# A change to a kernel

A Trainium2 kernel in raw Bass for eight cores. Each change is traced through the code before it is run; then its result is given, and at the end why.

## The inputs

From the reference program:

~~~python
D_MODEL = 1024
BATCH = 4
SEQ = 8192
DEPTH = 1
Q_BLOCK = 128
EPS = 1e-6
FOX_WIDTH = D_MODEL // 2
FOX_HEAD_DIM = 64
FOX_HEADS = FOX_WIDTH // FOX_HEAD_DIM
S5_WIDTH = D_MODEL // 2
S5_GROUP = 16
S5_GROUPS = S5_WIDTH // S5_GROUP
S5_STATE = 64
DT_MIN = 1e-3
DT_MAX = 1e-1
PROJ_SIZES = (FOX_WIDTH, FOX_WIDTH, FOX_WIDTH, FOX_HEADS, FOX_WIDTH,
              S5_WIDTH, S5_WIDTH,
              D_MODEL, D_MODEL)
PROJ_WIDTH = sum(PROJ_SIZES)
def setup_inputs(seed: int = 0) -> dict:
    key = jax.random.key(seed)
    ks = jax.random.split(key, 24)
    D, L, G, P, Cg = D_MODEL, DEPTH, S5_GROUPS, S5_STATE, S5_GROUP
    f32 = jnp.float32
    def nrm(k, shape, fan_in, s=1.0):
        return s * jax.random.normal(k, shape, f32) * fan_in ** -0.5
    x = jax.random.normal(ks[0], (BATCH, SEQ, D), f32)
    c = jax.random.normal(ks[1], (BATCH, D), f32)
    w_ada = nrm(ks[2], (L, D, 3 * D), D, 0.3)
    b_ada = 0.02 * jax.random.normal(ks[3], (L, 3 * D), f32)
    g_norm = 1.0 + 0.05 * jax.random.normal(ks[4], (L, D), f32)
    w_in = nrm(ks[5], (L, D, PROJ_WIDTH), D)
    b_f = 3.0 + 0.5 * jax.random.normal(ks[6], (L, FOX_HEADS), f32)
    n_idx = jnp.arange(P, dtype=f32)
    a_re = -0.5 + 0.01 * jax.random.normal(ks[7], (L, G, P), f32)
    a_im = jnp.broadcast_to(math.pi * n_idx, (L, G, P)) + 0.01 * jax.random.normal(ks[8], (L, G, P), f32)
    log_dt = jax.random.uniform(ks[9], (L, G), f32, math.log(DT_MIN), math.log(DT_MAX))
    b_re = nrm(ks[10], (L, G, P, Cg), 2 * Cg)
    b_im = nrm(ks[11], (L, G, P, Cg), 2 * Cg)
    c_re = nrm(ks[12], (L, G, Cg, P), 2 * P)
    c_im = nrm(ks[13], (L, G, Cg, P), 2 * P)
    d_skip = jax.random.normal(ks[14], (L, S5_WIDTH), f32)
    w_glu = nrm(ks[15], (L, S5_WIDTH, S5_WIDTH), S5_WIDTH)
    b_glu = 0.02 * jax.random.normal(ks[16], (L, S5_WIDTH), f32)
    w_up_a = nrm(ks[17], (L, FOX_WIDTH, D), FOX_WIDTH)
    w_up_b = nrm(ks[18], (L, S5_WIDTH, D), S5_WIDTH)
    w_out = nrm(ks[19], (L, D, D), D)
    g_final = 1.0 + 0.05 * jax.random.normal(ks[20], (D,), f32)
    return {"x": x, "c": c, "w_ada": w_ada, "b_ada": b_ada, "g_norm": g_norm,
            "w_in": w_in, "b_f": b_f, "a_re": a_re, "a_im": a_im, "log_dt": log_dt,
            "b_re": b_re, "b_im": b_im, "c_re": c_re, "c_im": c_im, "d_skip": d_skip,
            "w_glu": w_glu, "b_glu": b_glu, "w_up_a": w_up_a, "w_up_b": w_up_b,
            "w_out": w_out, "g_final": g_final}
~~~

## The kernel

This version passes the check below. Parts that the changes do not touch are left out, as marked.

~~~python
import math
import numpy as np
import ml_dtypes
from contextlib import ExitStack
import concourse.bass as bass
import concourse.mybir as mybir
from concourse.bass_utils import run_bass_kernel_spmd
F32 = mybir.dt.float32
BF16 = mybir.dt.bfloat16
I32 = mybir.dt.int32
AF = mybir.ActivationFunctionType
ALU = mybir.AluOpType
# ... lines 13 to 20 left out
NCH = 8
ORD = (6, 7, 5, 4, 3, 2, 1, 0)
NS = 16
# ... lines 24 to 30 left out
        self.sem = sem
# ... lines 32 to 36 left out
def build(NB=8):
    nc = bass.Bass("TRN2", target_bir_lowering=False)
    K = Ctx()
    K.nc = nc
# ... lines 41 to 44 left out
    K.x = din("x", [T, D])
    K.cT = din("cT", [128, 8])
    K.w_ada = din("w_ada", [D, 3 * D])
    K.bada_col = din("bada_col", [128, 24])
    K.bgate_rep = din("bgate_rep", [128, D])
    K.gn_col = din("gn_col", [128, 8])
    K.w_in = din("w_in", [D, PW])
    K.bf_rep = din("bf_rep", [128, 32])
    K.w_glu = din("w_glu", [512, 512])
    K.bglu_col = din("bglu_col", [128, 4])
    K.w_up_a = din("w_up_a", [512, D])
    K.w_up_b = din("w_up_b", [512, D])
    K.w_out = din("w_out", [D, D])
    K.gfin_rep = din("gfin_rep", [128, D])
    K.s5_lam = din("s5_lam", [32, 2, 2, 64])
    K.s5_ldt = din("s5_ldt", [128, 32])
    K.s5_b = din("s5_b", [128, 32, 16])
    K.s5_bs = din("s5_bs", [128, 32, 16])
    K.s5_c = din("s5_c", [512, 2, 2, 64])
    K.s5_d = din("s5_d", [128, 32])
    K.ident_b = din("ident_b", [128, 128], BF16)
    K.ident_f = din("ident_f", [128, 128])
    K.perm_in = din("perm_b", [128, 128], BF16)
    K.tri_in = din("tri_f", [128, 128])
    K.msk_in = din("msk_b", [128, 128], BF16)
    K.tmask = din("tmask", [128, 128])
    K.pid = din("pid", [128, 128])
    K.nvec = din("nvec", [128, 512])
    K.ones_in = din("ones_rows", [3, T], BF16)
    K.first_in = din("first", [128, 2])
    K.out = nc.dram_tensor("out", [T // 2, D], F32, kind="ExternalOutput").ap()
    K.hT_d = dscr("hT_d", [NCH, 128, 8, 512], BF16)
    K.K_d = dscr("K_d", [8, KR, T], BF16)
    K.Q_d = dscr("Q_d", [8, KR, T // 2], BF16)
    K.V_d = dscr("V_d", [8, 128, 64, 65], BF16)
    K.yaT_d = dscr("yaT_d", [NCH, 128, 4, 512], BF16)
    K.U_d = dscr("U_d", [2, 2, 32, 16, 8, 256], BF16)
    K.M_d = dscr("M_d", [32, 128, 10, 128], BF16)
    K.tab_d = dscr("tab_d", [32, 128, 2, 512], BF16)
    K.y_d = dscr("y_d", [8, 512, 512], BF16)
    K.wo_d = dscr("wo_d", [128, 8, D], BF16)
    with ExitStack() as es:
        K.sem = lambda name: es.enter_context(nc.semaphore(name))
        def sb(name, shape, dt=F32, stack=es):
            return stack.enter_context(nc.sbuf_tensor(name, list(shape), dt))
        def ps(name, shape, dt=F32, stack=es):
            return stack.enter_context(nc.psum_tensor(name, list(shape), dt))
        K.sb = sb
        K.ps = ps
        K.cst = sb("cst", [128, 4])
        K.id_b = sb("id_b", [128, 128], BF16)
        K.id_f = sb("id_f", [128, 128])
        K.perm = sb("perm", [128, 128], BF16)
        K.tri = sb("tri", [128, 128])
        K.msk = sb("msk", [128, 128], BF16)
        K.ones_f = sb("ones_f", [128, 128])
        K.first = sb("first_s", [128, 2])
        K.modc = sb("modc", [128, 16])
        K.acol = sb("acol", [128, 8])
        K.phi = sb("phi", [128, 32])
        K.mag16 = sb("mag16", [128, 32])
        K.w32 = sb("w32", [128, 8, 256])
        K.scr = sb("s5_scr", [128, 1280])
        K.cc = [sb(f"s5_C{i}T", [128, 32, 16]) for i in range(2)]
# ... lines 109 to 111 left out
        K.Kc = [kv[0:KR, i * 1024:(i + 1) * 1024] for i in range(NKV)]
        K.Vc = [vv[:, i * 520:(i + 1) * 520].rearrange("p (t e) -> p t e", t=8) for i in range(NKV)]
        K.Qb = [qv[i // 2][0:KR, (i % 2) * 512:(i % 2) * 512 + 512] for i in range(3)]
        K.s_kv = [K.sem(f"a_kv{i}") for i in range(NKV)]
        K.s_q = [K.sem(f"a_q{i}") for i in range(3)]
# ... lines 117 to 120 left out
NE = 25
NKV = 4
def front_plan():
    W = Ctx()
    W.blocks = []
    for s in range(NS):
        units = [(kind, s, i) for kind in ("Vu" if s == NS - 1 else "uV") for i in range(4)]
        if 1 <= s <= 4:
            units.insert(4, ("G", s, s - 1))
        units += [(kind, s, i) for kind in ("K",) + (("Q",) if s % 2 else ()) for i in range(4)]
        W.blocks.append(units)
    W.uses = [key for units in W.blocks for key in units]
    W.at = {key: i for i, key in enumerate(W.uses)}
    W.by, W.na, W.nd = {}, [], []
    a = d = 0
    turn = 0
    for key in W.uses:
        if key[0] == "G":
            W.by[key] = "D"
        elif key[1] == 0:
            W.by[key] = "A"
        else:
            W.by[key] = "AAD"[turn % 3]
            turn += 1
        a += W.by[key] == "A"
        d += W.by[key] == "D"
        W.na.append(a)
        W.nd.append(d)
    n = len(W.uses)
    W.pe, W.act, W.dve, W.sp = [[[] for _ in range(n)] for _ in range(4)]
    def first(s):
        return W.at[W.blocks[s][0]]
    squares = [None, first(0), first(1) + 3, first(2), first(3) + 1, first(3) + 13] + [first(s - 2) + 8 for s in range(6, NS)]
    turns = [None, (7, 9, 10, 11), (11, 12, 14, 15), (8, 9, 10, 11), (9, 11, 12, 14)] + [(4, 6, 7, 9)] * (NS - 5)
    for s in range(1, NS):
# ... lines 156 to 162 stand in the diff
            (W.dve if k % 2 else W.act)[t + 1].append(("turned", s, k))
    for g in range(32):
        t = 15 + (9 * g) // 2
        W.dve[t].append(("P", g))
        W.dve[t + 1].append(("Q", g))
        W.pe[t + 4].append(("m", g))
        W.act[t + 5].append(("m", g))
        W.dve[t + 5].append(("m", g))
        W.sp[t + 6].append(("m", g))
    for b in range(16):
        t = 161 + 4 * b
        W.dve[t].append(("t", b))
        W.act[t + 2].append(("t", b))
        W.sp[t + 3].append(("t", b))
    for sl in range(4):
        W.pe[sl + 10].append(("c", sl))
        W.dve[sl + 11].append(("c", sl))
    for q in range(4):
        t = W.at[("G", q + 1, q)]
        if q < 3:
            W.sp[t + 1].append(("wa", q + 1))
        t = first(5) + 12 * q
        W.sp[t - 10].append(("wi", q))
        W.dve[t].append(("wo", q))
        W.sp[t + 1].append(("wo", q))
    for ch in range(NCH):
# ... lines 189 to 196 stand in the diff
    W.sp[W.at[("K", NS - 1, 2)]].append(("first",))
    for half in range(2):
        for fc in range(4):
            W.sp[W.at[("u", 8 * half + 7, fc)] + 1].append(("u", half, fc))
    return W
def front(K):
    nc = K.nc
    pe, act, dve, pool, sp = nc.tensor, nc.scalar, nc.vector, nc.gpsimd, nc.sync
    W = front_plan()
    blocks, uses, at, by = W.blocks, W.uses, W.at, W.by
    NPF = 3
    XT = (2, 3, 0, 1)
    with ExitStack() as st:
        def sb(name, shape, dt=F32):
            return K.sb(name, shape, dt, st)
        def ps(name, shape, dt=F32):
            return K.ps(name, shape, dt, st)
        uT = sb("p_uT", [128, 4, 16, 256], BF16)
        wk = sb("wk", [128, 8, 512], BF16)
        wu = sb("wu", [128, 8, 512], BF16)
        wv = sb("wv", [128, 8, 512], BF16)
        wq = sb("wq", [128, 8, 512], BF16)
        wf = sb("wf", [128, 8, 8], BF16)
        xt = sb("p_x", [128, 4, D])
        hn = [sb(f"p_hn{i}", [128, 4, D], BF16) for i in range(2)]
        hT = [sb(f"p_hT{i}", [128, 8, 512], BF16) for i in range(2)]
        Ks = [sb(f"p_K{i}", [128, 4, 512], BF16) for i in range(2)]
        Qs = sb("p_Q", [128, 4, 512], BF16)
        Vs = [sb(f"p_V{i}", [128, 8, 4, 65], BF16) for i in range(2)]
        ss = [sb(f"p_ss{i}", [128, 4]) for i in range(2)]
        rstd = [sb(f"p_rstd{i}", [128, 4]) for i in range(2)]
        bf_s = sb("p_bf", [128, 8, 4])
        lg = [sb(f"p_lg{i}", [128, 8, 2, 4]) for i in range(2)]
        Tt = sb("p_Tt", [128, 8, 2, 4])
        PS_ = sb("p_pairs", [128, 8, 4])
# ... lines 232 to 235 left out
        R = [sb(f"p_R{i}", [64, 3, 128], BF16) for i in range(2)]
        RN = [sb(f"p_RN{i}", [64, 3, 128], BF16) for i in range(2)]
        cT_s = sb("cT_s", [128, 8])
        bada_s = sb("bada_s", [128, 24])
        gn_s = sb("gn_s", [128, 8])
        gate_bc = sb("gate_bc", [128, D])
        bg_s = sb("bg_s", [128, 256])
        w32, scr = K.w32, K.scr
        ada = [uT[:, i].rearrange("p e n -> p (e n)").bitcast(F32) for i in range(4)]
        ada += [w[:].rearrange("p k n -> p (k n)").bitcast(F32) for w in (hT[1], wq, wk)] + [w32[:].rearrange("p k n -> p (k n)")]
        mod_row = [w[0:1].rearrange("p f n -> p (f n)").bitcast(F32) for w in Ks]
        ar, ai, dt_, zr, zi = [sb("s5_" + n, [128, 32]) for n in ("ar", "ai", "dt", "zr", "zi")]
        th, sh, am1r, am1i, rl2, kr, ki, tq = [sb(f"s5_sm{i}", [128, 32]) for i in range(8)]
        smi = sb("s5_smi", [128, 32], I32)
        big = sb("s5_big", [128, 9, NE * 32])
        ZR, ZI, MAG, SN, CS, w1, w2, ALR, ALI = [big[:, i].rearrange("p (k g) -> p k g", k=NE) for i in range(9)]
        wi = gate_bc[:, 0:NE * 32].bitcast(I32).rearrange("p (k g) -> p k g", k=NE)
        CAt = big[:, 0, 0:17 * 32].rearrange("p (k g) -> p k g", k=17)
        CBt = big[:, 1, 0:17 * 32].rearrange("p (k g) -> p k g", k=17)
        big1 = big[:].rearrange("p i n -> p (i n)")
        cTrep = big1[:, 1600:2624].rearrange("p (k n) -> p k n", k=8)
        wo16 = big1[:, 1600:2624].bitcast(BF16).rearrange("p (k n) -> p k n", k=8)
        tk = big1[:, 0:1024].rearrange("p (g n) -> p g n", g=2)
        rr = big1[:, 1024:2048].rearrange("p (g n) -> p g n", g=2)
        ra = big1[:, 2048:3072].rearrange("p (g n) -> p g n", g=2)
        tcs = [big1[:, 3072 + 1024 * i:4096 + 1024 * i].bitcast(BF16).rearrange("p (g c n) -> p g c n", g=2, c=2) for i in range(2)]
        nv = sb("tab_nv", [128, 512])
        sgn = sb("s5_sgn", [128, 1])
        Bn = sb("s5_Bn", [128, 32, 16])
        Bs = sb("s5_Bs", [128, 32, 16])
        P3 = [sb(f"s5_P{i}", [128, 3, 16, 8], BF16) for i in range(2)]
        Q17 = [sb(f"s5_Q{i}", [128, 17, 16], BF16) for i in range(2)]
        c_in = scr[:, 0:1024].rearrange("p (s n) -> p s n", s=4)
        lam_in = scr[0:32, 1024:1280]
        u1, u2 = scr[:, 0:384], scr[:, 384:768]
        CrT, CiT = K.cc
        Dcol = sb("s5_Dcol", [128, 32])
# ... lines 273 to 279 stand in the diff
        pmd = ps("s5_psd", [128, 256])
        misc = ps("p_misc", [128, 512])
        pmq = pma[:, 0:256]
        prow = [PF[0][0:1], PF[1][0:1], PF[2][0:1], misc[0:1]]
        ptb = pma[:, 256:384].bitcast(BF16).rearrange("p (d q) -> p d q", d=2)
        pfg = misc[:, 0:32].rearrange("p (t h) -> p t h", t=4)
        pcum, ptot = misc[:, 32:96], misc[:, 96:160]
        pgt = misc[0:64, 160:288]
        s_idb = K.sem("f_id_b")
        s_dt = K.sem("f_s5_in_dt")
        s_fst = K.sem("f_first")
        s_cst = K.sem("f_const")
        s_s5a = K.sem("f_s5_in_lam_c")
        s_s5b = K.sem("f_s5_in_rest")
        s_cin = K.sem("f_s5_in_c")
        s_small = K.sem("f_small")
        s_ones = K.sem("f_ones")
        s_bf = K.sem("f_bf")
        s_cT = K.sem("f_cT")
        s_adw = [K.sem(f"f_ada_w{i}") for i in range(8)]
        s_ada = K.sem("f_ada")
        s_row = K.sem("f_row")
        s_g1 = K.sem("p_G_copied")
        s_col = K.sem("f_col")
        s_mod = K.sem("f_mod")
        s_tp = K.sem("f_tp")
        s_tpc = K.sem("f_tp_copied")
        s_arg = K.sem("f_act_arg")
        s_fun = K.sem("f_act_fun")
        s_crep = K.sem("f_crep")
        s_w32 = K.sem("f_w32")
        s_bg = K.sem("f_bg")
        s_gate = K.sem("f_gate_bc")
        s_wo = K.sem("f_wo_mul")
        s_wos = K.sem("f_wo_st")
        s_PQ = K.sem("f_PQ")
# ... lines 316 to 322 stand in the diff
        s_wu, s_wv, s_wk, s_wq = [K.sem("f_w" + n) for n in "uvkq"]
        s_x = [K.sem(f"p_x{i}") for i in range(4)]
        s_xq = [K.sem(f"p_x_pool{i}") for i in range(4)]
        s_sq = K.sem("p_sq")
        s_cst0 = K.sem("f_cst")
        s_sr = K.sem("p_root")
        s_rs = K.sem("p_rstd")
        s_hnp = K.sem("p_hn_pool")
        s_hnd = K.sem("p_hn_dve")
        s_tr = K.sem("p_tr")
        s_hTa = K.sem("p_hT_act")
        s_hTd = K.sem("p_hT_dve")
        s_pf = K.sem("p_pf")
        s_pfa = K.sem("p_pf_act")
        s_pfd = K.sem("p_pf_dve")
        s_one = K.sem("p_V_ones")
        s_f = K.sem("p_f")
        s_lg = K.sem("p_lg")
        s_lf = K.sem("p_lg_act")
        s_cum = K.sem("p_cum")
        s_G = K.sem("p_G")
        s_gt = K.sem("p_G_turned")
        s_R = K.sem("p_rows")
        s_rst = [K.sem(f"p_rows_st{i}") for i in range(2)]
        s_hst = K.sem("p_hT_st")
        s_kst = [K.sem(f"p_K_st{i}") for i in range(2)]
        s_vst = [K.sem(f"p_V_st{i}") for i in range(2)]
        s_qst = K.sem("p_Q_st")
        s_uh = [K.sem(f"p_u_st{i}") for i in range(4)]
        s_v = K.sem("f_dve")
        def evicted(engine, key):
            i = at[key]
            if by[key] == "A":
                engine.wait_ge(s_pfa, W.na[i])
            else:
                engine.wait_ge(s_pfd, W.nd[i])
# ... lines 359 to 364 stand in the diff
                sp.wait_ge(s_vst[i], 16 * 8)
# ... lines 366 to 371 stand in the diff
                pool.wait_ge(s_tst[i], 16 * 8)
            for fc in range(4):
                pool.wait_ge(s_uh[fc], 64)
# ... lines 375 to 380 stand in the diff
                sp.wait_ge(s_ones, 256)
                sp.wait_ge(s_wo, 4)
                sp.wait_ge(s_PQ, 64)
                sp.wait_ge(s_qst, 32 * (g + 1))
                sp.wait_ge(s_rst[0], 256 * (g // 2 + 1))
                sp.wait_ge(s_rst[1], 256 * (g // 2))
                for i in range(2):
                    sp.wait_ge(s_kst[i], 32 * NKV)
                    sp.wait_ge(s_vst[i], 16 * NKV)
                for h in range(3):
                    sp.dma_start(out=K.Qb[h], in_=K.Q_d[h, :, g * 512:(g + 1) * 512]).then_inc(K.s_q[h], 16)
                for c in range(NKV):
                    sp.dma_start(out=K.Kc[c], in_=K.K_d[0, :, c * 1024:(c + 1) * 1024]).then_inc(K.s_kv[c], 16)
                    sp.dma_start(out=K.Vc[c], in_=K.V_d[0, :, 8 * c:8 * c + 8, :]).then_inc(K.s_kv[c], 16)
            def event(key):
                kind = key[0]
                if kind == "first":
                    first_keys()
                    return
                if kind == "m":
# ... lines 401 to 407 stand in the diff
                    sp.dma_start(out=K.tab_d[2 * b:2 * b + 2].rearrange("g p c n -> p g c n"), in_=tcs[b % 2]).then_inc(s_tst[b % 2], 16)
                elif kind == "wa":
                    q = key[1]
                    sp.wait_ge(s_pf, at[("G", q, q - 1)] + 1)
                    sp.dma_start(out=w32[:], in_=K.w_ada[:, 2048 + q * 256:2048 + (q + 1) * 256].rearrange("(kc p) n -> p kc n", p=128)).then_inc(s_w32, 16)
                    sp.wait_ge(s_gate, q)
                    sp.dma_start(out=bg_s[:], in_=K.bgate_rep[:, q * 256:(q + 1) * 256]).then_inc(s_bg, 16)
                elif kind == "wi":
                    q = key[1]
                    if q == 0:
                        sp.wait_ge(s_pf, at[("G", 4, 3)] + 1)
                    else:
                        sp.wait_ge(s_wo, q)
                    sp.dma_start(out=w32[:], in_=K.w_out[:, q * 256:(q + 1) * 256].rearrange("(kc p) n -> p kc n", p=128)).then_inc(s_w32, 16)
                elif kind == "wo":
                    q = key[1]
                    sp.wait_ge(s_wo, q + 1)
# ... lines 425 to 436 stand in the diff
                    for d in range(2):
                        sp.dma_start(out=K.U_d[half, d, 8 * fc:8 * fc + 8].rearrange("g c i n -> (g c) i n"),
                                     in_=uT[:, fc, 8 * d:8 * d + 8, :]).then_inc(s_uh[fc], 16)
            sp.dma_start(out=cT_s[:], in_=K.cT).then_inc(s_cT, 16)
            sp.dma_start(out=lam_in, in_=K.s5_lam.rearrange("g a d p -> g (a d p)")).then_inc(s_s5a, 16)
            sp.dma_start(out=K.id_f[:], in_=K.ident_f).then_inc(s_s5a, 16)
            for kc in range(8):
                sp.dma_start(out=ada[kc], in_=K.w_ada[kc * 128:(kc + 1) * 128, 0:2048]).then_inc(s_adw[kc], 16)
            for dst, src in ((bada_s, K.bada_col), (gn_s, K.gn_col)):
                sp.dma_start(out=dst[:], in_=src).then_inc(s_small, 16)
            sp.dma_start(out=K.first[:], in_=K.first_in).then_inc(s_fst, 16)
            for t in XT:
                sp.wait_ge(s_hnp if t < 2 else s_hnd, t % 2 + 1)
                sp.dma_start(out=xt[:, t], in_=K.x[512 + t * 128:640 + t * 128, :]).then_inc(s_x[t], 16)
            for dst, src in ((K.tri, K.tri_in), (K.perm, K.perm_in), (K.msk, K.msk_in)):
                sp.dma_start(out=dst[:], in_=src).then_inc(s_cst, 16)
            sp.dma_start(out=c_in, in_=K.s5_c.rearrange("(s q) a d p -> q s (a d p)", q=128)).then_inc(s_cin, 16)
            sp.dma_start(out=bf_s[:], in_=K.bf_rep.rearrange("p (h t) -> p h t", h=8)).then_inc(s_bf, 16)
            for dst, src in ((Bn, K.s5_b), (Bs, K.s5_bs), (Dcol, K.s5_d), (tmask, K.tmask), (pid, K.pid), (nv, K.nvec)):
                sp.dma_start(out=dst[:], in_=src).then_inc(s_s5b, 16)
            sp.wait_ge(s_ada, 8)
            sp.dma_start(out=w32[:], in_=K.w_ada[:, 2048:2304].rearrange("(kc p) n -> p kc n", p=128)).then_inc(s_w32, 16)
            sp.dma_start(out=bg_s[:], in_=K.bgate_rep[:, 0:256]).then_inc(s_bg, 16)
            for h in range(8):
                sp.dma_start(out=K.K_d[h, 67:70, :], in_=K.ones_in).then_inc(s_ones, 16)
                sp.dma_start(out=K.Q_d[h, 64:67, :], in_=K.ones_in[:, 0:T // 2]).then_inc(s_ones, 16)
            for i in range(len(uses)):
                for key in W.sp[i]:
                    event(key)
        def pool_prog():
            def x_in(s, t):
                r0 = s * 512 + t * 128
                pool.wait_ge(s_hnp if t < 2 else s_hnd, 2 * (s - 1) + t % 2 + 1)
                pool.dma_start(out=xt[:, t], in_=K.x[r0:r0 + 128, :]).then_inc(s_xq[t], 16)
            def norm(s):
# ... lines 472 to 494 left out
            for s in range(NS):
# ... lines 496 to 507 left out
                for half in range(2):
                    pool.dma_start(out=K.K_d.rearrange("(f a) r n -> a r f n", a=2)[half, 0:64, :, s * 512:(s + 1) * 512],
                                   in_=Ks[s % 2][half * 64:half * 64 + 64]).then_inc(s_kst[s % 2], 16)
                if s % 2 == 1:
                    b = s // 2
                    both_evicted(pool, ("Q", s, 3))
                    for half in range(2):
                        pool.dma_start(out=K.Q_d.rearrange("(f a) r n -> a r f n", a=2)[half, 0:64, :, b * 512:(b + 1) * 512],
# ... lines 516 to 520 left out
        def pe_prog():
# ... lines 522 to 541 left out
            def side(key):
# ... lines 543 to 568 left out
                elif kind == "f":
                    ch = key[1]
                    pe.wait_ge(s_lf, 2 * (ch + 1))
                    lg2 = lg[ch % 2][:].rearrange("p h o t -> p (h o t)")
                    pe.matmul(pcum, lhsT=K.tri[:], rhs=lg2, start=True, stop=True)
                    pe.matmul(ptot, lhsT=K.ones_f[:], rhs=lg2, start=True, stop=True).then_inc(s_cum, 1)
                else:
                    ch = key[1]
                    pe.wait_ge(s_G, ch + 1)
# ... lines 578 to 659 left out
        def act_prog():
# ... lines 661 to 670 left out
            def root(s):
# ... lines 672 to 680 left out
                    turned_free(act, s)
                for i in range(2):
                    kc = 2 * k + i
                    mm = act.activation(out=hT[s % 2][:, kc, :], in_=turn_bank(s, k)[:, i, :], func=AF.Identity,
                                        bias=K.modc[:, kc:kc + 1], scale=K.acol[:, kc:kc + 1])
                mm.then_inc(s_hTa, 1)
            def evict(key):
                kind, s, fc = key
                p_t = PF[at[key] % NPF]
                act.wait_ge(s_pf, at[key] + 1)
                target_free(act, kind, s, fc)
                if kind == "K":
                    mm = copy(Ks[s % 2][:, fc, :], p_t[:], 1.0)
                elif kind == "Q":
                    mm = copy(Qs[:, fc, :], p_t[:], 0.125)
                elif kind == "V":
                    mm = copy(Vs[s % 2][:, :, fc, 0:64], p_t[:].rearrange("p (h e) -> p h e", h=8), 1.0)
                else:
                    o, n0 = s % 2, (s // 2) % 4 * 32
                    src = p_t[:].rearrange("p (n e) -> p e n", e=16)
                    dst = uT[:, fc, :, o * 128 + n0:o * 128 + n0 + 32]
                    if s == 0:
                        copy(dst[:, :, 0:8], src[:, :, 0:8], K.first[:, 0:1])
                        mm = copy(dst[:, :, 8:32], src[:, :, 8:32], 1.0)
                    else:
                        mm = copy(dst, src, 1.0)
                mm.then_inc(s_pfa, 1)
            def side(key):
                kind = key[0]
                if kind == "sq":
                    _, s, i = key
                    square(s, XT[i])
                    if i == 3:
                        root(s)
                elif kind == "turned":
# ... lines 716 to 731 stand in the diff
                    act.activation(out=tcs[b % 2][:, :, 1, :], in_=rr, func=AF.Sin, scale=TPI).then_inc(s_tf, 1)
                    act.wait_ge(s_ta, 2 * b + 2)
                    act.activation(out=tcs[b % 2][:, :, 0, :], in_=ra, func=AF.Sin, scale=-2 * PI, bias=K.cst[:, 2:3]).then_inc(s_tf, 1)
                else:
                    ch = key[1]
                    lg2 = lg[ch % 2][:].rearrange("p h o t -> p (h o t)")
                    act.wait_ge(s_lg, 2 * ch + 2)
                    act.activation(out=lg2, in_=lg2, func=AF.Exp, scale=-1.0).then_inc(s_lf, 1)
                    act.wait_ge(s_lf, 2 * ch + 1)
                    act.activation(out=lg2, in_=lg2, func=AF.Ln, bias=K.cst[:, 1:2], scale=1.0).then_inc(s_lf, 1)
            act.dma_start(out=dt_[:], in_=K.s5_ldt).then_inc(s_dt, 16)
            for t in XT:
                act.dma_start(out=xt[:, t], in_=K.x[t * 128:(t + 1) * 128, :]).then_inc(s_x[t], 16)
            act.dma_start(out=K.id_b[:], in_=K.ident_b).then_inc(s_idb, 16)
            act.wait_ge(s_dt, 16)
            act.activation(out=dt_[:], in_=dt_[:], func=AF.Exp).then_inc(s_fun, 1)
            act.wait_ge(s_arg, 1)
            act.activation(out=MAG, in_=ZR, func=AF.Exp).then_inc(s_fun, 1)
            act.activation(out=th[:], in_=zr[:], func=AF.Tanh, scale=0.5).then_inc(s_fun, 1)
            for t in XT:
                square(0, t)
            act.wait_ge(s_cst0, 1)
            root(0)
            act.wait_ge(s_arg, 2)
            act.activation(out=SN, in_=w1, func=AF.Sin).then_inc(s_fun, 1)
            act.wait_ge(s_arg, 3)
            act.activation(out=CS, in_=w1, func=AF.Sin).then_inc(s_fun, 1)
            act.wait_ge(s_arg, 4)
            act.activation(out=sh[:], in_=am1r[:], func=AF.Sin).then_inc(s_fun, 1)
            act.wait_ge(s_ada, 8)
            for j in range(4):
                act.activation(out=mod_row[j // 2][:, j % 2 * 512:j % 2 * 512 + 512], in_=prow[j], func=AF.Copy).then_inc(s_row, 1)
            act.wait_ge(s_mod, 1)
            turned(0, 0)
            turned(0, 2)
# ... lines 767 to 774 left out
        def dve_prog():
# ... lines 776 to 793 left out
            def root(s):
# ... lines 795 to 842 left out
            def products(k, out, a, b, fa, fb, v1, v2):
                if k >= 1:
                    dve.wait_ge(s_PQ, k)
                dve.tensor_tensor(out=v1, in0=a, in1=fa, op=ALU.mult)
                step(dve.tensor_tensor(out=v2, in0=b, in1=fb, op=ALU.mult))
                dve.tensor_tensor(out=out, in0=v1, in1=v2, op=ALU.add).then_inc(s_PQ, 1)
            def side(key):
                kind = key[0]
                if kind == "root":
                    root(key[1])
                elif kind == "turned":
                    turned(*key[1:])
                elif kind == "c":
                    sl = key[1]
                    dve.wait_ge(s_tp, 3 + sl)
                    for part, dst in enumerate((CrT, CiT)):
                        dve.tensor_copy(out=dst[:, sl * 8:(sl + 1) * 8, :],
                                        in_=(pma, pmd)[part][:, 0:128].rearrange("p (g c) -> p g c", g=8)).then_inc(s_tpc, 1)
                elif kind == "P":
                    g = key[1]
                    if g == 0:
                        dve.wait_ge(s_tpc, 10)
                        dve.wait_ge(s_s5b, 96)
                    if g >= 2:
                        dve.wait_ge(s_m, g - 1)
                    shape = [128, 3, 16, 8]
                    fa, fb = [x[:, 1:25, g].rearrange("p (b a) -> p b a", b=3).unsqueeze(2).to_broadcast(shape) for x in (ALR, ALI)]
                    a, b = [x[:, g, :].unsqueeze(1).unsqueeze(3).to_broadcast(shape) for x in (Bn, Bs)]
                    v1, v2 = [x.rearrange("p (b c a) -> p b c a", b=3, c=16) for x in (u1, u2)]
                    products(2 * g, P3[g % 2][:], a, b, fa, fb, v1, v2)
                elif kind == "Q":
                    g = key[1]
                    shape = [128, 17, 16]
                    fa, fb = [x[:, :, g].unsqueeze(2).to_broadcast(shape) for x in (CAt, CBt)]
                    a, b = [x[:, g, :].unsqueeze(1).to_broadcast(shape) for x in (CrT, CiT)]
                    v1, v2 = [x[:, 0:272].rearrange("p (a c) -> p a c", a=17) for x in (u1, u2)]
# ... lines 879 to 888 stand in the diff
                    dve.scalar_tensor_tensor(out=M_[:, 4, :], in0=pid[:], scalar=Dcol[:, g:g + 1], in1=tt[:],
                                             op0=ALU.mult, op1=ALU.add).then_inc(s_md, 1)
                elif kind == "t":
                    b = key[1]
                    if b == 0:
                        dve.wait_ge(s_wos, 64)
                    if b >= 1:
                        dve.wait_ge(s_tf, 2 * b)
                    for gg in range(2):
                        mm = dve.tensor_scalar(out=tk[:, gg, :], in0=nv[:], scalar1=K.phi[:, 2 * b + gg:2 * b + gg + 1], scalar2=MAGIC,
                                               op0=ALU.mult, op1=ALU.add)
                    step(mm)
                    step(dve.tensor_scalar(out=tk, in0=tk, scalar1=-MAGIC, scalar2=None, op0=ALU.add))
                    for gg in range(2):
                        mm = dve.scalar_tensor_tensor(out=rr[:, gg, :], in0=nv[:], scalar=K.phi[:, 2 * b + gg:2 * b + gg + 1], in1=tk[:, gg, :],
                                                      op0=ALU.mult, op1=ALU.subtract)
                    mm.then_inc(s_ta, 1)
                    dve.wait_ge(s_ta, 2 * b + 1)
                    dve.scalar_tensor_tensor(out=ra, in0=rr, scalar=-1.0, in1=rr, op0=ALU.mult, op1=ALU.max).then_inc(s_ta, 1)
                elif kind == "wo":
                    q = key[1]
                    dve.wait_ge(s_w32, 16 * (5 + q))
                    if q >= 1:
                        dve.wait_ge(s_wos, 16 * q)
                    dve.wait_ge(s_gate, 4)
                    dve.tensor_tensor(out=wo16, in0=w32[:], in1=gate_bc[:, q * 256:(q + 1) * 256].unsqueeze(1).to_broadcast([128, 8, 256]),
                                      op=ALU.mult).then_inc(s_wo, 1)
                elif kind == "f":
                    ch = key[1]
                    E_, Ep = EX[ch % 2], EX[(ch + 1) % 2]
                    dve.wait_ge(s_cum, ch + 1)
                    if ch >= 1:
                        dve.wait_ge(s_gt, ch)
                    pA = pcum.rearrange("p (h o t) -> p h o t", h=8, o=2)
                    step(dve.tensor_copy(out=Tt[:].rearrange("p h o t -> p (h o t)"), in_=ptot))
                    dve.tensor_tensor(out=PS_[:], in0=Tt[:, :, 0, :], in1=Tt[:, :, 1, :], op=ALU.add)
                    if ch == 0:
# ... lines 926 to 933 left out
                    if ch == 0:
# ... lines 935 to 937 left out
                else:
                    ch = key[1]
                    R_, N_ = R[ch % 2], RN[ch % 2]
                    dve.wait_ge(s_gt, ch + 1)
                    if ch >= 2:
                        dve.wait_ge(s_rst[ch % 2], 256 * (ch // 2))
                    dve.tensor_copy(out=g1[:], in_=pgt).then_inc(s_g1, 1)
                    dve.wait_ge(s_g1, ch + 1)
# ... lines 946 to 950 left out
                    dve.tensor_scalar(out=N_[:], in0=R_[:], scalar1=-1.0, scalar2=None, op0=ALU.mult).then_inc(s_R, 1)
# ... lines 952 to 977 left out
            root(0)
# ... lines 979 to 1019 left out
            root(1)
# ... lines 1021 to 1047 left out
def attn_tiles():
    tiles = []
    for o in range(NCH):
# ... lines 1051 to 1062 left out
def plan():
    W = Ctx()
    tiles = attn_tiles()
    W.tiles = tiles
    W.NSLOT = len(tiles) // 2
    W.first = [next(i for i, t in enumerate(tiles) if t[0] * 8 + t[1] == u) for u in range(64)]
    W.last = [W.first[u + 1] - 1 if u + 1 < 64 else len(tiles) - 1 for u in range(64)]
# ... lines 1070 to 1072 left out
    for b in range(NCH + 1):
        if b < NCH:
# ... lines 1075 to 1077 left out
        if b < NCH:
# ... lines 1079 to 1089 left out
    turned = [(W.last[8 * g + 7] // 2 + 3, [("T", g, 0), ("T", g, 1)]) for g in range(NCH)]
    due = {}
    W.units, W.bank, W.start, W.end = [], {}, {}, {}
    W.before = {}
    W.mm_at = []
# ... lines 1095 to 1143 left out
        W.end[key] = e
        W.units.append(key)
        W.bank[key] = bank
# ... lines 1147 to 1186 left out
    W.n_mm = n_mm
    dve = [e for _, e in sorted(enumerate(dve), key=lambda t: (t[1][0], t[1][1], t[0]))]
    act = [e for _, e in sorted(enumerate(act), key=lambda t: (t[1][0], t[1][1], t[0]))]
    W.end_slot = max(dve[-1][0], act[-1][0], len(n_mm)) + 1
    W.dve_at = [[k for s, _, k in dve if s == a] for a in range(W.end_slot + 1)]
    W.act_at = [[k for s, _, k in act if s == a] for a in range(W.end_slot + 1)]
    W.d1, W.dn, W.an = {}, {}, {}
    c = 0
    for _, _, key in dve:
        W.d1[key] = c + 1
        c += DVE_OPS[key[0]]
        W.dn[key] = c
    for i, (_, _, key) in enumerate(act):
        W.an[key] = i + 1
    W.pf = {key: i + 1 for i, key in enumerate(W.units)}
    return W
def stage2(K):
    nc = K.nc
    pe, act, dve, pool, sp = nc.tensor, nc.scalar, nc.vector, nc.gpsimd, nc.sync
    W = plan()
    tiles, NSLOT, first, last = W.tiles, W.NSLOT, W.first, W.last
    with ExitStack() as st:
        def sb(name, shape, dt=F32):
            return K.sb(name, shape, dt, st)
# ... lines 1211 to 1245 left out
        M = [m1[:, i * 1280:(i + 1) * 1280].rearrange("p (m q) -> p m q", m=10) for i in range(2)]
        X = [m1[:, 2560 + i * 512:2560 + (i + 1) * 512].rearrange("p (w n) -> p w n", w=2) for i in range(2)]
        t1, t2 = xj[0][:, 0:512], xj[0][:, 512:1024]
        Z, th5 = xj[1][:, 0:512], xj[1][:, 512:1024]
        xs = [xj[2][:, 0:512], xj[3][:, 0:512]]
        x2 = [xj[2][:, 512:1024], xj[3][:, 512:1024]]
        S = [ps(f"a_S{i}", [128, 1024]) for i in range(2)]
        O = [ps(f"a_O{i}", [128, 512]) for i in range(2)]
        PD = [ps(f"z_pf{i}", [128, 512]) for i in range(2)]
        banks = [PD[0][:], PD[1][:], S[0][:, 0:512], S[0][:, 512:1024], S[1][:, 0:512], S[1][:, 512:1024], O[0][:], O[1][:]]
        s_kv, s_q = K.s_kv, K.s_q
        s_qk = K.sem("a_qk")
        s_exp = K.sem("a_exp")
        s_pv = K.sem("a_pv")
        s_yst = K.sem("a_yst")
        s_pf = K.sem("z_pe")
        s_act = K.sem("z_act")
        s_dve = K.sem("z_dve")
        s_M = [K.sem(f"q_M{i}") for i in range(2)]
        s_y5 = [K.sem(f"q_st{i}") for i in range(2)]
        s_wz = K.sem("z_wz")
        s_wg = K.sem("z_wg")
        s_wu = K.sem("z_wu")
        s_wo = K.sem("z_wo")
        s_c = K.sem("z_const")
        s_bgl = K.sem("z_bgl")
        s_gf = K.sem("z_gfin")
        s_h = [K.sem(f"z_h{i}") for i in range(2)]
        s_ya = K.sem("z_ya")
        s_yb = K.sem("z_yb")
        s_x = [K.sem(f"z_x{i}") for i in range(4)]
        s_out = [K.sem(f"z_out{i}") for i in range(4)]
        pf, an, d1, dn = W.pf, W.an, W.d1, W.dn
        chunks = [(g, h, c) for g in range(NCH) for h in range(8) for c in range(ORD[g] + 1)]
        chunk_at = {key: i for i, key in enumerate(chunks)}
        chunk_last = [first[g * 8 + h] + 8 * c + 7 if c < ORD[g] else last[g * 8 + h] for g, h, c in chunks]
# ... lines 1282 to 1287 stand in the diff
                if i < NKV:
                    continue
                if c == 0 and u >= 3:
                    sp.wait_ge(s_pv, last[u - 3] + 1)
                    sp.dma_start(out=Qb[u % 3], in_=K.Q_d[h, :, ORD[g] * 512:(ORD[g] + 1) * 512]).then_inc(s_q[u % 3], 16)
                sp.wait_ge(s_pv, chunk_last[i - NKV] + 1)
                sp.dma_start(out=Kc[i % NKV], in_=K.K_d[h, :, c * 1024:(c + 1) * 1024]).then_inc(s_kv[i % NKV], 16)
                sp.dma_start(out=Vc[i % NKV], in_=K.V_d[h, :, 8 * c:8 * c + 8, :]).then_inc(s_kv[i % NKV], 16)
                if i in turned_at:
                    sp.wait_ge(s_dve, dn["T", g - 1, 1])
                    sp.dma_start(out=K.yaT_d[g - 1], in_=yaS[:]).then_inc(s_yst, 16)
            sp.wait_ge(s_dve, dn["T", NCH - 1, 1])
            sp.dma_start(out=K.yaT_d[NCH - 1], in_=yaS[:]).then_inc(s_yst, 16)
            for i in range(4):
                sp.wait_ge(s_out[i], 16 * NCH)
        def pool_prog():
            def s5_in(g):
                if g >= 2:
                    pool.wait_ge(s_pf, pf["Y", g - 2])
                    pool.wait_ge(s_dve, dn["x", g - 2])
                pool.dma_start(out=M[g % 2], in_=K.M_d[g]).then_inc(s_M[g % 2], 16)
                for half in range(2):
                    pool.dma_start(out=U[g % 2][:, :, half * 256:(half + 1) * 256], in_=K.U_d[half, :, g].rearrange("d c i n -> (c i) d n")).then_inc(s_M[g % 2], 16)
                pool.dma_start(out=tb[g % 2], in_=K.tab_d[g]).then_inc(s_M[g % 2], 16)
            def weight(dst, src, sem):
                pool.dma_start(out=dst, in_=src.rearrange("(kc p) n -> p kc n", p=128)).then_inc(sem, 16)
            def late_in(i):
                half, part = (slice(0, 512), slice(512, 1024)), (i - 6) % 2
                if i == 2:
                    pool.dma_start(out=hTb[0][:], in_=K.hT_d[ORD[0]]).then_inc(s_h[0], 16)
                elif i == 3:
                    weight(wza[:], K.w_in[:, C_ZA:C_ZA + 512], s_wz)
                elif i == 4:
                    weight(wzb[:], K.w_in[:, C_ZB:C_ZB + 512], s_wz)
                elif i == 5:
                    weight(wgl[:], K.w_glu, s_wz)
                elif i in (6, 7):
                    weight(wga[:, :, half[part]], K.w_in[:, C_GA + 512 * part:C_GA + 512 * part + 512], s_wg)
                elif i in (8, 9):
                    weight(wgb[:, :, half[part]], K.w_in[:, C_GB + 512 * part:C_GB + 512 * part + 512], s_wg)
                elif i == 10:
                    weight(wua[:], K.w_up_a, s_wu)
                elif i == 11:
                    weight(wub[:], K.w_up_b, s_wu)
                elif i == 12:
                    pool.dma_start(out=wo[:], in_=K.wo_d).then_inc(s_wo, 16)
            def x_in(b, t):
                r0 = (2 * ORD[b] + 1) * 512 + t * 128
                pool.dma_start(out=xj[t][:], in_=K.x[r0:r0 + 128, :]).then_inc(s_x[t], 16)
            def yb_in(b):
                for fc in range(4):
                    pool.dma_start(out=ybP[:, fc], in_=K.y_d[:, fc * 128:(fc + 1) * 128, ORD[b] * 64:(ORD[b] + 1) * 64].rearrange("j p n -> p j n")
                                   ).then_inc(s_yb, 16)
            K.stored_for_pool(pool)
            pool.dma_start(out=bgl[:], in_=K.bglu_col).then_inc(s_c, 16)
# ... lines 1343 to 1348 stand in the diff
                if g % 2 == 0:
                    late_in(g // 2)
                if g == 32:
                    pool.wait_ge(s_yst, 16)
                    pool.dma_start(out=yaT[:], in_=K.yaT_d[0]).then_inc(s_ya, 16)
                pool.wait_ge(s_dve, dn["yo", g - 2])
                pool.dma_start(out=K.y_d[:, (g - 2) * 16:(g - 1) * 16, :], in_=yo[g % 2][:]).then_inc(s_y5[g % 2], 16)
            for i in range(2):
                pool.wait_ge(s_y5[i], 16 * 16)
            yb_in(0)
            for t in range(4):
                x_in(0, t)
            for b in range(NCH):
                if b >= 1:
                    for t in range(4):
                        pool.wait_ge(s_dve, dn["fin", b - 1] - 3 + t)
                        n = 4 * ORD[b - 1] + t
                        pool.dma_start(out=K.out[n * 128:(n + 1) * 128, :], in_=xj[t][:]).then_inc(s_out[t], 16)
                if b + 1 < NCH:
                    if b >= 1:
                        pool.wait_ge(s_pf, pf["gb", b - 1, 7])
                    pool.dma_start(out=hTb[(b + 1) % 2][:], in_=K.hT_d[ORD[b + 1]]).then_inc(s_h[(b + 1) % 2], 16)
                    pool.wait_ge(s_dve, dn["nat", b])
                    yb_in(b + 1)
                    pool.wait_ge(s_dve, dn["za", b, 3])
                    pool.wait_ge(s_yst, 16 * (b + 2))
                    pool.dma_start(out=yaT[:], in_=K.yaT_d[b + 1]).then_inc(s_ya, 16)
                if b >= 1:
                    for t in range(4):
                        pool.wait_ge(s_out[t], 16 * b)
                        x_in(b, t)
            b = NCH - 1
            for t in range(4):
                pool.wait_ge(s_dve, dn["fin", b] - 3 + t)
                n = 4 * ORD[b] + t
                pool.dma_start(out=K.out[n * 128:(n + 1) * 128, :], in_=xj[t][:]).then_inc(s_out[t], 16)
        def pe_prog():
# ... lines 1386 to 1440 left out
            def dense():
                for key in W.units:
# ... lines 1443 to 1456 left out
                    elif kind == "Y":
                        g = key[1]
                        M_, X_ = M[g % 2], X[g % 2]
                        U_ = U[g % 2].rearrange("p d (h o n) -> p d h o n", h=2, o=2)[:, :, :, 1, :]
                        pe.matmul(p[:, 0:256], lhsT=M_[:, 4, :], rhs=U_[:, 0], start=True, stop=False)
                        yield
                        pe.matmul(p[:, 256:512], lhsT=M_[:, 5, :], rhs=U_[:, 0], start=False, stop=False)
                        yield
                        pe.matmul(p[:, 256:512], lhsT=M_[:, 4, :], rhs=U_[:, 1], start=False, stop=False)
                        yield
                        pe.wait_ge(s_dve, dn["x", g])
                        for e in range(2):
                            pe.matmul(p[:, e * 256:(e + 1) * 256], lhsT=M_[:, 6 + e, :], rhs=X_[:, 0, :], start=False, stop=False)
                            yield
                            mm = pe.matmul(p[:, e * 256:(e + 1) * 256], lhsT=M_[:, 8 + e, :], rhs=X_[:, 1, :], start=False, stop=(e == 1))
# ... lines 1472 to 1760 left out
def core_inputs(inp, b, NB=8, jc=0):
# ... lines 1762 to 1774 left out
    before, own = token_rows(jc)
    xb = np.zeros((NCH, 2, 4, 128, D), f)
    xb[:, 1] = x[own].reshape(NCH, 4, 128, D)
# ... lines 1778 to 1815 left out
~~~

## The check

Each version is built for the chip and then run in the instruction-level simulator with its race detector on. The run must end, and the outputs must be finite and agree with the reference within bounds. A version can fail by a data race, a semaphore race, a deadlock, NaN or inf, wrong values, a read of memory that it has not written, or a refusal by the build. The simulator fills memory that was never written with NaN and refuses most reads of bytes that still belong to an earlier tile.

## Change 1, to the kernel above

~~~diff
--- before.py
+++ after.py
@@ -156,7 +156,7 @@
         for i in range(4):
             W.act[squares[s] + i].append(("sq", s, i))
         if s >= 2:
-            W.dve[squares[s] + 4].append(("root", s))
+            W.dve[squares[s] + (6 if s >= 6 and s % 2 else 4)].append(("root", s))
         for k in range(4):
             t = first(s - 1) + turns[s][k]
             W.pe[t].append(("turn", s, k))
@@ -189,8 +189,9 @@
         t = W.at[("V", 2 * ch + 1, 3)]
         W.act[t + 1].append(("f", ch))
         late = 8 if ch == NCH - 1 else 10
-        W.pe[t + 4].append(("f", ch))
-        W.dve[t + 5].append(("f", ch))
+        wait = 4 if ch == NCH - 1 else 6
+        W.pe[t + wait].append(("f", ch))
+        W.dve[t + wait + 1].append(("f", ch))
         W.pe[t + late].append(("g", ch))
         W.dve[t + late + 1].append(("g", ch))
         W.sp[t + late + 2].append(("g", ch))
@@ -273,7 +274,8 @@
         tmask = sb("s5_tmask", [128, 128])
         pid = sb("s5_pid", [128, 128])
         tt = sb("s5_tt", [128, 128])
-        Mg = [sb(f"s5_M{i}", [128, 10, 128], BF16) for i in range(2)]
+        Mg = [sb(f"s5_M{i}", [128, 10, 128], BF16)[:] for i in range(2)]
+        Mg += [big1[:, 4096:4736].bitcast(BF16).rearrange("p (m q) -> p m q", m=10)]
         ptr = [ps(f"p_ptr{i}", [128, 2, 512], BF16) for i in range(2)]
         PF = [ps(f"p_pf{i}", [128, 512]) for i in range(NPF)]
         pma = ps("s5_psa", [128, 512])
@@ -316,7 +318,7 @@
         s_m = K.sem("f_m_pe")
         s_ma = K.sem("f_m_act")
         s_md = K.sem("f_m_dve")
-        s_mst = [K.sem(f"f_M_st{i}") for i in range(2)]
+        s_mst = [K.sem(f"f_M_st{i}") for i in range(3)]
         s_ta = K.sem("f_tab_arg")
         s_tf = K.sem("f_tab_fun")
         s_tst = [K.sem(f"f_tab_st{i}") for i in range(2)]
@@ -359,6 +361,13 @@
         def both_evicted(engine, key):
             engine.wait_ge(s_pfa, W.na[at[key]])
             engine.wait_ge(s_pfd, W.nd[at[key]])
+        def rows(ch):
+            sp.wait_ge(s_R, ch + 1)
+            for h in range(8):
+                sp.dma_start(out=K.K_d[h, 64:67, ch * 1024:(ch + 1) * 1024].rearrange("r (t n) -> t r n", n=128),
+                             in_=R[ch % 2][h * 8:(h + 1) * 8]).then_inc(s_rst[ch % 2], 16)
+                sp.dma_start(out=K.Q_d[h, 67:70, ch * 512:(ch + 1) * 512].rearrange("r (t n) -> t r n", n=128),
+                             in_=RN[ch % 2][h * 8 + 4:(h + 1) * 8]).then_inc(s_rst[ch % 2], 16)
         def stored_for_sp(sp):
             for i in range(2):
                 sp.wait_ge(s_kst[i], 32 * 8)
@@ -366,6 +375,10 @@
                 sp.wait_ge(s_rst[i], 16 * 16 * 4)
             sp.wait_ge(s_qst, 32 * 8)
             sp.wait_ge(s_wos, 64)
+        def rows_stored(pool):
+            for i in range(2):
+                pool.wait_ge(s_rst[i], 16 * 16 * 4)
+        K.rows_stored = rows_stored
         def stored_for_pool(pool):
             for i in range(2):
                 pool.wait_ge(s_mst[i], 16 * 16)
@@ -375,6 +388,7 @@
             pool.wait_ge(s_hst, 16 * 8)
             pool.wait_ge(s_wos, 64)
         K.stored_for_sp, K.stored_for_pool = stored_for_sp, stored_for_pool
+        K.last_rows = lambda: rows(NCH - 1)
         def sp_prog():
             def first_keys():
                 g = ORD[0]
@@ -401,7 +415,7 @@
                     g = key[1]
                     sp.wait_ge(s_ma, g + 1)
                     sp.wait_ge(s_md, g + 1)
-                    sp.dma_start(out=K.M_d[g], in_=Mg[g % 2][:]).then_inc(s_mst[g % 2], 16)
+                    sp.dma_start(out=K.M_d[g], in_=Mg[g % 3]).then_inc(s_mst[g % 3], 16)
                 elif kind == "t":
                     b = key[1]
                     sp.wait_ge(s_tf, 2 * b + 2)
@@ -425,12 +439,8 @@
                     sp.dma_start(out=K.wo_d[:, :, q * 256:(q + 1) * 256], in_=wo16).then_inc(s_wos, 16)
                 elif kind == "g":
                     ch = key[1]
-                    sp.wait_ge(s_R, ch + 1)
-                    for h in range(8):
-                        sp.dma_start(out=K.K_d[h, 64:67, ch * 1024:(ch + 1) * 1024].rearrange("r (t n) -> t r n", n=128),
-                                     in_=R[ch % 2][h * 8:(h + 1) * 8]).then_inc(s_rst[ch % 2], 16)
-                        sp.dma_start(out=K.Q_d[h, 67:70, ch * 512:(ch + 1) * 512].rearrange("r (t n) -> t r n", n=128),
-                                     in_=RN[ch % 2][h * 8 + 4:(h + 1) * 8]).then_inc(s_rst[ch % 2], 16)
+                    if ch < NCH - 1:
+                        rows(ch)
                 else:
                     _, half, fc = key
                     both_evicted(sp, ("u", 8 * half + 7, fc))
@@ -716,16 +726,18 @@
                     turned(*key[1:])
                 elif kind == "m":
                     g = key[1]
-                    M_ = Mg[g % 2]
+                    M_ = Mg[g % 3]
                     act.wait_ge(s_m, g + 1)
-                    if g >= 2:
-                        act.wait_ge(s_mst[g % 2], 16 * (g // 2))
+                    if g >= 3:
+                        act.wait_ge(s_mst[g % 3], 16 * (g // 3))
                     copy(M_[:, 0:2, :], ptb, 1.0)
                     copy(M_[:, 2:4, 64:128], ptb[:, :, 0:64], -1.0)
                     copy(M_[:, 2:4, 0:64], ptb[:, :, 64:128], 1.0)
                     copy(M_[:, 8:10, :].rearrange("p m q -> p (m q)"), pmq, 1.0).then_inc(s_ma, 1)
                 elif kind == "t":
                     b = key[1]
+                    if b == 1:
+                        act.wait_ge(s_mst[2], 16 * len(range(2, 32, 3)))
                     if b >= 2:
                         act.wait_ge(s_tst[b % 2], 16 * (b // 2))
                     act.wait_ge(s_ta, 2 * b + 1)
@@ -879,10 +891,10 @@
                     products(2 * g + 1, Q17[g % 2][:], a, b, fa, fb, v1, v2)
                 elif kind == "m":
                     g = key[1]
-                    M_ = Mg[g % 2]
+                    M_ = Mg[g % 3]
                     dve.wait_ge(s_m, g + 1)
-                    if g >= 2:
-                        dve.wait_ge(s_mst[g % 2], 16 * (g // 2))
+                    if g >= 3:
+                        dve.wait_ge(s_mst[g % 3], 16 * (g // 3))
                     step(dve.tensor_tensor(out=tt[:], in0=pmd[:, 0:128], in1=tmask[:], op=ALU.mult))
                     dve.tensor_copy(out=M_[:, 5, :], in_=pmd[:, 128:256])
                     dve.tensor_copy(out=M_[:, 6:8, :].rearrange("p m q -> p (m q)"), in_=Q17[g % 2][:, 1:17, :].rearrange("p a c -> p (a c)"))
@@ -1282,6 +1294,7 @@
         chunk_first = [first[g * 8 + h] + 8 * c for g, h, c in chunks]
         turned_at = {next(i for i, (g, h, c) in enumerate(chunks) if g == o and chunk_first[i] >= first[8 * o] + (48 if o < NCH - 1 else 25)) for o in range(1, NCH)}
         def sp_prog():
+            K.last_rows()
             K.stored_for_sp(sp)
             for i, (g, h, c) in enumerate(chunks):
                 u = g * 8 + h
@@ -1343,6 +1356,7 @@
             s5_in(0)
             s5_in(1)
             pool.dma_start(out=gfin[:], in_=K.gfin_rep).then_inc(s_gf, 16)
+            K.rows_stored(pool)
             for g in range(2, 34):
                 if g < 32:
                     s5_in(g)
~~~

### Trace

1. The diff, hunk by hunk.
 - `root` on DVE moves from +4 to +6 for odd s >= 6.
 - `f` moves on PE from t+4 to t+6, and on DVE from t+5 to t+7, except for chunk 7.
 - `Mg` gains a third slot, carved from `big1[:, 4096:4736]`, and its first two entries become APs.
 - `s_mst` grows from two semaphores to three.
 - The row stores become `rows(ch)`, stored through `s_rst`.
 - `rows_stored` is added, and `K.last_rows` is exported.
 - SP `m` uses `Mg[g % 3]` and `s_mst[g % 3]`.
 - SP `g` skips chunk 7.
 - ACT `m` and DVE `m` use modulo 3 with waits at 16*(g//3). ACT `t` at b == 1 waits on `s_mst[2]`.
 - Stage 2 SP begins with `K.last_rows()`, and stage 2 Pool waits in `K.rows_stored` before its g loop.

2. Root delay. For s = 7, `squares` is first(5)+8. Block 5 is odd, so it has 8 + 4 + 4 = 16 units. The root moves from offset 12 to offset 14, still inside block 5. The turn of s = 7 starts at first(6)+4, six units later. For s = 15 the root is at first(13)+14 and the turn at first(14)+4. Nothing that the root needs is scheduled after it. The `root` and `norm` bodies are left out, so only the positions can be checked, and they remain in order.

3. `f` delay. In a block s = 2ch+1 >= 5 the V units are 4..7, so t is offset 7. PE `f` now falls at offset 13, DVE `f` at 14, and PE `g` at t+10, that is offset 1 of the next block. The order f, DVE f, g stays. For chunk 7, `wait` is 4 and `late` is 8, so the positions are as before. PE still waits `s_lf` 2(ch+1), and DVE waits `s_cum` ch+1. Does a logit matmul into `misc` now meet the later read of `pcum`? The waits guarding `pfg` are in left-out lines, so this is not settled and carries no weight.

4. Third slot, size and legality. `big` holds 9*800 = 7200 floats per partition. 4096..4736 is 640 floats, which is 1280 bf16 = 10*128, so the shape fits. `big1` is defined before `Mg`. `Mg[g % 3]` without `[:]` is an AP for all three entries, and `M_[:, 0:2, :]` slices it normally.

5. Who else holds those bytes? `w1` is big index 5, floats 4000..4800, and `tcs[1]` is 4096..5120. CAt (0..544), CBt (800..1344), wo16 (1600..2624), ALR (5600..) and ALI (6400..) are apart. Can m(2) overwrite `w1` while setup still reads it? ACT's Sin reads of `w1` precede ACT `m` on the same engine and were consumed through `s_fun`. DVE's setup uses precede its `P`/`Q` products in program order. ACT `m` for g = 2 waits `s_m` 3, which comes from PE after the products. The PE wait is in left-out lines, but the shown structure orders it as for g = 0 and 1.

6. `tcs[1]` against `Mg[2]`. ACT `t` for b = 1 first writes `tcs[1]`. The new wait is 16*len(range(2, 32, 3)): g = 2, 5, ..., 29 is ten stores, so 160. Store g = 29 is scheduled at 15 + 130 + 6 = 151, and ACT `t` for b = 1 is at 165 + 2 = 167. The wait can be met and covers every read of the slot. DVE `t` writes only tk, rr and ra, below float 3072. That overlap closes.

7. Slot reuse. For g = 3 (slot 0) the wait is 16*1, satisfied by store 0. For g = 5 (slot 2) it is 16*1, by store 2. For g = 17 (slot 2) it is 16*5, by stores 2, 5, 8, 11 and 14. For g = 31 (slot 1) it is 16*10, by stores 1, 4, ..., 28. Each SP store waits `s_ma` and `s_md` g+1, so two stores on one semaphore are never in flight together. The Trainium skill warns that shared in-flight DMA semaphores can fill one another's count; that does not arise here.

8. Final totals of `s_mst`. Slot 0 serves g = 0, 3, ..., 30, which is 11 stores: 176. Slot 1 serves 1, 4, ..., 31, also 11: 176. Slot 2 ends at 160. The sum is 32 stores, matching 32 groups. The only printed increment is the SP store `.then_inc(s_mst[g % 3], 16)`.

9. Who waits on those totals? `stored_for_pool` appears in the diff as context, unchanged: `for i in range(2):` then `pool.wait_ge(s_mst[i], 16 * 16)`. This asks for 256 on `s_mst[0]`. With two slots each semaphore collected 16 stores and 256 was exact. Now `s_mst[0]` stops at 176, so 256 is never reached. Is the function live? `K.stored_for_sp, K.stored_for_pool = stored_for_sp, stored_for_pool` exports it, and stage 2's `pool_prog` calls `K.stored_for_pool(pool)` before any `s5_in`. No later M store exists to lift the count.

10. What follows on Pool: the queue blocks there, so `bgl`, `s5_in(0)` and every later load are never issued. `s_M`, `s_c` and `s_h` get no increments from it, so the dense work that needs M, U and the tables cannot go on, and no output is stored by Pool. SP's last wait, `sp.wait_ge(s_out[i], 16 * NCH)`, is never met either.

11. Deferred rows. `K.last_rows()` runs first on SP in stage 2. It waits `s_R` 8, already produced by DVE in the front, then issues 16 stores into `s_rst[1]`. The total there is 4 chunks * 16 * 16 = 1024, matching `16 * 16 * 4` in both waiters. `first_keys` with g = 6 needs `s_rst[0]` 256*4 and `s_rst[1]` 256*3, which chunks 0..6 supply. No cycle there. R and RN leave the front's stack before these stores finish. Could a stage 2 tile written early reuse their bytes? The stage 2 allocations are left out, so an overlap cannot be shown. The Pool loads that would land first sit behind the wait of step 9 anyway.

12. Weighing. A race over R and RN is only possible and rests on unseen addresses. The Pool wait for 256 on a semaphore that ends at 176 is certain on every schedule. The front should finish, and stage 2 should then hang with Pool stuck in `stored_for_pool`. The forecast is a deadlock.

Verdict before the run: it deadlocks (chance of passing: 2 in 100).

### Result

The version deadlocked.

~~~text
DeadlockException: Deadlock detected!
simulate(): machine quiescent with 5 timeline(s) still parked — deadlock:
  Core 0: PL is stuck at I-29731 (EventSemaphore): f_M_st0 (Sem145) is 176 and must be >= 256. Everything found on this core that adds to it has run; SP I-316 (DMACopy, kernel.py:418) is the last in program order.
  Core 0: DVE is stuck at I-30209 (EventSemaphore, just before kernel.py:1716): z_const (Sem212) is 0 and must be >= 16. PL I-29741 (DMACopy, kernel.py:1355) would add 16, but comes 10 instructions after I-29731, where PL is stuck.
  Core 0: SP is stuck at I-7183 (EventSemaphore, just before kernel.py:1307): a_pv (Sem199) is 0 and must be >= 8. PE I-8190 (Matmult, kernel.py:1440) would add 1, but comes 7 instructions after I-8183, where PE is stuck; 2111 more instructions would add to it.
  Core 0: ACT is stuck at I-25685 (EventSemaphore, just before kernel.py:1598): z_bgl (Sem213) is 0 and must be >= 1. DVE I-30210 (TensorScalarPtr, kernel.py:1716) would add 1, but comes 1 instruction after I-30209, where DVE is stuck.
  Core 0: PE is stuck at I-8183 (EventSemaphore, just before kernel.py:1418): a_exp (Sem198) is 0 and must be >= 1. ACT I-25687 (Activation, kernel.py:1598) would add 1, but comes 2 instructions after I-25685, where ACT is stuck; 1055 more instructions would add to it.
~~~

## Trying a fix

Step 9 found it: Pool, stuck at `f_M_st0` 176 against 256, is in `stored_for_pool`, whose `16 * 16` predates the third slot. The other four stuck engines follow. A repair that waits directly for every store must await 176, 176 and 160 on the three semaphores, including the unwaited `s_mst[2]`.

~~~diff
--- before.py
+++ after.py
@@ -381,6 +381,7 @@
         K.rows_stored = rows_stored
         def stored_for_pool(pool):
+            for i in range(3):
+                pool.wait_ge(s_mst[i], 16 * len(range(i, 32, 3)))
             for i in range(2):
-                pool.wait_ge(s_mst[i], 16 * 16)
                 pool.wait_ge(s_tst[i], 16 * 8)
             for fc in range(4):
~~~

The three waits now equal the totals of 11, 11 and 10 stores, all issued in the front, so Pool passes and `M_d` is complete before `s5_in(0)`. `s_tst` keeps its own loop over two semaphores. The remaining risk is what the hang hid: stage 2 tiles that might reuse the bytes of `R[1]` and `RN[1]` before the deferred rows are read. `rows_stored` seems placed for that, so a pass is more likely than not. Chance of passing: 82 in 100.

The patched version passed the check.

The run confirms that the hang is gone, and the hidden `R[1]` and `RN[1]` risk, guessed from left-out lines, did not show; the version was not run on a chip. `rows_stored` stands after the loads of `bgl`, `s5_in(0)`, `s5_in(1)` and `gfin`, so it cannot hold those loads back; where the stage 2 tiles lie is not printed. The patch cures the fault and gives up no part of the change. "must await" and "unwaited" are false of `s_mst[2]`: ACT waits for its 160 at `b == 1`, and Pool inherits that through `s_tst`.

## Why change 1 failed

The rule is from the code: a wait total must not exceed the increments issued, and a wait meant to cover every store must equal them. Two slots with half of the 32 stores each made the old total exact. A chip would hang too: the Trainium skill's hang page names unsatisfiable semaphore waits as a usual cause (not run).

The trace in hindsight. The forecast was right, by the right cause. Steps 8 and 9 decided it. Step 3 overstates one point: it puts the V units at 4..7 in every block s = 2ch+1 >= 5, but block 15 is ordered `"Vu"`, so there they are 0..3 and t is offset 3. The positions for chunk 7 are unchanged by the diff, so the verdict does not depend on it.

Step 3 left the `misc` read open, step 5 rested on the left-out PE wait, step 2 on the left-out `root` and `norm` bodies, and step 11 on the left-out stage 2 allocations. The patched version keeps the late `R` and `RN` stores, the delayed `f` and `root`, and the third slot, and it passed, so the simulator reported no fault in those; that settles nothing about the chip.

To carry over. When the number of slots in a buffer rotation changes, recount every wait total on the per-slot semaphores, including final waits in functions that the change leaves untouched, and check that the stores of every slot are waited for, directly or through another wait.
